# A change to a kernel

A Trainium2 kernel in raw Bass. Each change is traced through the code before it is run; then its result is given, and at the end why.

## The inputs

From the reference program:

~~~python
D_MODEL = 1024
BATCH = 1
SEQ = 512
DEPTH = 2
HEAD_DIM = 64
NSA_HEADS = 8
NSA_KV_GROUPS = 1
NSA_HPG = NSA_HEADS // NSA_KV_GROUPS
SB_HEADS = 4
SB_HEAD_DIM = 128
ROPE_THETA = 500000.0
ROT_DIM = HEAD_DIM // 4
CMP_BLOCK = 32
CMP_STRIDE = 16
CMP_HIDDEN = 256
SEL_BLOCK = 64
SEL_TOP_N = 8
WINDOW = 512
Q_BLOCK = 128
D_FF = 4 * D_MODEL
RMS_EPS = 1e-6
NSA_W = NSA_HEADS * HEAD_DIM
KV_W = NSA_KV_GROUPS * HEAD_DIM
SB_W = SB_HEADS * SB_HEAD_DIM
IN_W = NSA_W + 6 * KV_W + 3 * NSA_HEADS + 3 * SB_W + 2 * D_MODEL
GRID_W = 64
CTX_LEN = 256
N_MIXERS = 2
D_FF_2 = 4 * D_MODEL
N_MOD = 6
NORM_EPS = 1e-6
MLA_HEADS = 8
MLA_NOPE = 128
MLA_ROPE = 64
MLA_V = 128
MLA_Q_RANK = 384
MLA_KV_RANK = 256
ROPE_BASE = 10000.0
GLA_HEADS = 4
GLA_DK = D_MODEL // 2 // GLA_HEADS
GLA_DV = D_MODEL // GLA_HEADS
GLA_GATE_RANK = 16
GLA_TAU = 16.0
GLA_CHUNK = 64
_drawn_inputs = setup_inputs
def setup_inputs(seed=0):
    out = dict(first_inputs(seed))
    for name, value in second_inputs(seed + 1).items():
        if name != "x":
            out[name + "_2"] = value
    return out
def setup_inputs(seed=0):
    import zlib
    import numpy as np
    out = dict(_drawn_inputs(seed))
    spreads = {}
    factors = {'ctx_2': 2.671,
     'norm_g_2': 5.792,
     'mla_g_q_2': 8.0,
     'mla_g_kv_2': 8.0,
     'gla_b_gate_2': 6.349,
     'gla_g_o_2': 8.0}
    for name, (base, spread) in spreads.items():
        noise = np.random.default_rng([zlib.crc32(name.encode()), seed]).standard_normal(out[name].shape)
        drawn = base * np.exp(spread * noise) if base else spread * noise
        out[name] = jnp.asarray(drawn.astype(out[name].dtype))
    for name, factor in factors.items():
        out[name] = (out[name] * factor).astype(out[name].dtype)
    return out
~~~

## The kernel

This version passes the check below. Parts that the changes do not touch are left out, as marked.

~~~python
from contextlib import ExitStack, contextmanager
import numpy as np
import concourse.bass as bass
from concourse import mybir
F32 = mybir.dt.float32
F32R = mybir.dt.float32r
I32 = mybir.dt.int32
U32 = mybir.dt.uint32
ALU = mybir.AluOpType
ACT = mybir.ActivationFunctionType
AX_X = mybir.AxisListType.X
P = 128
D = 1024
KT = D // P
SEQ = 512
CTX = 256
TOK = SEQ + CTX
DEPTH = 2
UNIT = 2048
# ... lines 20 to 28 left out
UNITS_QKV = 10
UNITS_CMP = 4
UNITS_MERGE = 12
UNITS_OUT = 4
FF_GROUPS = 8
UNITS_FF = 4 * FF_GROUPS
UNITS_1 = UNITS_QKV + UNITS_MERGE + UNITS_OUT + UNITS_FF
ADA_TURNS = 6 * DEPTH
# ... lines 37 to 42 left out
CH = 64
# ... lines 44 to 71 left out
    return np.concatenate([t[n] for n in CONSTS], 1).astype(np.float32)
# ... lines 73 to 78 left out
    tok = np.arange(SEQ)
# ... lines 80 to 89 left out
class Bag:
    pass
def load_unit(sp, k, n, src, width=UNIT, it=0, per=0):
    if n >= 2:
        sp.wait_ge(k.w_hi, n - 1 + per * it)
        sp.wait_ge(k.w_lo, n - 1 + per * it)
    sp.dma_start(k.raw[:, n % 2, 0:width], src).then_inc(k.w_loaded[n % 2], 16)
def split_hi(act, k, n, used=None, width=UNIT, it=0, per=0):
    act.wait_ge(k.w_loaded[n % 2], 16 * (n // 2 + 1) + 8 * per * it)
    if used is not None:
        act.wait_ge(*used)
    act.activation(k.whi[:, n % 2, 0:width], k.raw[:, n % 2, 0:width], ACT.Copy).then_inc(k.w_hi, 1)
def split_lo(dve, k, n, width=UNIT, it=0, per=0):
    dve.wait_ge(k.w_hi, n + 1 + per * it)
    dve.tensor_tensor(k.wlo[:, n % 2, 0:width], k.raw[:, n % 2, 0:width],
                      k.whi[:, n % 2, 0:width].bitcast(F32), ALU.subtract).then_inc(k.w_lo, 1)
def unit_ready(pe, k, n, it=0, per=0):
    pe.wait_ge(k.w_lo, n + 1 + per * it)
def mm3(pe, outs, whi, wlo, xs, start, stop):
    for c, (out, (xhi, xlo)) in enumerate(zip(outs, xs)):
        pe.matmul(out, whi, xhi, start=start, stop=False)
        pe.matmul(out, whi, xlo, start=False, stop=False)
# ... lines 112 to 119 left out
def dense_tile(pe, k, outs, w_tiles, x_hi, x_lo, tok, x_wait=None, rows=None):
    for i in rows or range(len(w_tiles)):
        whi, wlo = w_tiles[i]
        if x_wait is not None:
# ... lines 124 to 127 left out
def unit_tiles(k, n, off, kt, cols, m):
    out = []
    for i in range(kt):
        a = off + i * cols + m * P
        out.append((k.whi[:, n % 2, a:a + P], k.wlo[:, n % 2, a:a + P]))
    return out
def keep_busy(pe, k, count, bank=4):
    for _ in range(count):
# ... lines 136 to 146 stand in the diff
        self.stat = k.ps[:, 3584:3584 + self.nt]
    def at(self, it):
        return Norm(self.k, self.name, self.src, self.kt, self.tok, self.bank, it, self.sems)
    def act_square(self, act, t):
        k, tok = self.k, self.tok
        if t >= 2:
            act.wait_ge(self.summed, t - 1 + self.kt * self.it)
        act.activation(k.sqt[:, t % 2, 0:tok], self.src[:, t, 0:tok], ACT.Square,
                       scale=float((self.kt * P) ** -0.5)).then_inc(self.squared, 1)
# ... lines 156 to 162 stand in the diff
        for t in range(self.kt):
            if before is not None:
                before(act, t)
            self.act_square(act, t)
            if t == 0:
                self.act_table(act)
        self.act_root(act)
    def pe_add(self, pe, t):
        k = self.k
        pe.wait_ge(self.squared, t + 1 + self.kt * self.it)
        for c0, w in chunks(self.tok):
            last = pe.matmul(self.sums[:, c0:c0 + w], k.c["ones"], k.sqt[:, t % 2, c0:c0 + w],
                             start=t == 0, stop=t == self.kt - 1)
        last.then_inc(self.summed, 1)
    def act_square_behind(self, act, t):
        k, tok = self.k, self.tok
        if t >= 2:
            act.wait_ge(self.gathered, max(1, t - 2))
        act.activation(k.sqt[:, t % 2, 0:tok], self.src[:, t, 0:tok], ACT.Square,
                       scale=float((self.kt * P) ** -0.5)).then_inc(self.squared, 1)
    def dve_gather(self, dve, t):
        k, tok = self.k, self.tok
# ... lines 185 to 187 left out
        dve.wait_ge(self.squared, t + 1)
        if t >= 2:
# ... lines 190 to 195 stand in the diff
        keep_busy(pe, k, 3 * self.nt // 2, 1 if self.tok == SEQ else 3)
        pe.wait_ge(self.gathered, self.kt - 1)
        for c0, w in chunks(self.tok):
            last = pe.matmul(self.sums[:, c0:c0 + w], k.c["ones"], k.acc[:, c0:c0 + w], start=True, stop=True)
        last.then_inc(self.summed, self.kt)
    def pe_all(self, pe, before=5):
        keep_busy(pe, self.k, before * self.pause, self.free)
        for t in range(self.kt):
            self.pe_add(pe, t)
        self.pe_spread(pe)
    def pe_spread(self, pe):
# ... lines 207 to 218 left out
    def dve_all(self, dve):
        k = self.k
        dve.wait_ge(self.column, 1 + self.it)
        dve.reciprocal(k.nst[:, 0:self.nt], self.stat).then_inc(self.inverse, 1)
        dve.wait_ge(self.inverse, 1 + self.it)
        for j in range(self.nt):
            dve.tensor_scalar(k.diag[:, j * P:(j + 1) * P], k.c["ident"], k.nst[:, j:j + 1], None,
                              ALU.mult).then_inc(self.diag, 1)
        dve.wait_ge(self.spread, 1 + self.it)
class Normed:
    def __init__(self, k, name, norm, hi, lo, parts):
        self.k, self.norm, self.hi, self.lo, self.parts = k, norm, hi, lo, parts
        self.scaled, self.hi_done, self.lo_done = [k.sem(f"{name}_{s}") for s in ("scaled", "hi_done", "lo_done")]
    def dve(self, dve):
        k, n = self.k, self.norm
        kt = n.kt
        np_ = len(self.parts)
        def lo(t):
            dve.wait_ge(self.hi_done, np_ * (t + 1))
            for c0, w, scale, shift in self.parts:
                src = k.sqt[:, t % 2, c0:c0 + w]
                hi = self.hi[:, t, c0:c0 + w].bitcast(F32)
                dst = self.lo[:, t, c0:c0 + w]
                if shift is None:
                    dve.tensor_tensor(dst, src, hi, ALU.subtract).then_inc(self.lo_done, 1)
# ... lines 244 to 246 left out
        for t in range(kt):
            if t >= 2:
                dve.wait_ge(self.lo_done, np_ * (t - 1))
            for c0, w, scale, shift in self.parts:
                dve.scalar_tensor_tensor(k.sqt[:, t % 2, c0:c0 + w], n.src[:, t, c0:c0 + w],
                                         scale[:, t:t + 1], n.rb[:, c0:c0 + w], ALU.mult,
                                         ALU.mult).then_inc(self.scaled, 1)
# ... lines 254 to 256 left out
    def act(self, act):
        k, n = self.k, self.norm
        np_ = len(self.parts)
        for t in range(n.kt):
            act.wait_ge(self.scaled, np_ * (t + 1))
            for c0, w, scale, shift in self.parts:
                act.activation(self.hi[:, t, c0:c0 + w], k.sqt[:, t % 2, c0:c0 + w], ACT.Identity,
                               bias=0.0 if shift is None else shift[:, t:t + 1]).then_inc(self.hi_done, 1)
    def pe_wait(self, pe, t):
        pe.wait_ge(self.lo_done, len(self.parts) * (t + 1))
class Residual:
    def __init__(self, k, name, norm, x, parts):
        self.k, self.norm, self.x, self.parts = k, norm, x, parts
        self.scaled, self.even, self.odd = [k.sem(f"{name}_{s}") for s in ("scaled", "even", "odd")]
    def add(self, e, t, sem):
        n = self.norm
        e.wait_ge(self.scaled, len(self.parts) * (t + 1))
        e.tensor_tensor(self.x[:, t, 0:n.tok], self.x[:, t, 0:n.tok], n.src[:, t, 0:n.tok], ALU.add).then_inc(sem, 1)
    def dve(self, dve):
        n = self.norm
        for t in range(n.kt):
            for c0, w, scale in self.parts:
                dve.scalar_tensor_tensor(n.src[:, t, c0:c0 + w], n.src[:, t, c0:c0 + w], scale[:, t:t + 1],
                                         n.rb[:, c0:c0 + w], ALU.mult, ALU.mult).then_inc(self.scaled, 1)
# ... lines 281 to 285 left out
    def wait(self, e, t):
        e.wait_ge(self.odd if t % 2 else self.even, t // 2 + 1)
def split_first(dve, k, n, count=2, width=UNIT):
    for m in range(n, n + count):
        dve.wait_ge(k.w_loaded[m % 2], 16 * (m // 2 + 1))
        dve.tensor_copy(k.whi[:, m % 2, 0:width], k.raw[:, m % 2, 0:width]).then_inc(k.w_hi, 1)
    for m in range(n, n + count):
        split_lo(dve, k, m, width)
def first_tiles(pe, k, n, cols, count, tok, x_wait, ready):
# ... lines 295 to 297 left out
    for i in range(KT):
        x_wait(i)
        xs = [(k.hhi[:, i, c0:c0 + cw], k.hlo[:, i, c0:c0 + cw]) for c0, cw in chunks(tok)]
        for j in range(count):
# ... lines 302 to 323 stand in the diff
            for u in range(1, UNITS_QKV):
                n = n0 + u
                unit_ready(pe, k, n)
                if u < UNITS_QKV - 2:
# ... lines 328 to 334 left out
                else:
                    for t in range(QT):
# ... lines 337 to 341 left out
                                       [w], i == 0, i == KT - 1)
                        last.then_inc(ready, 1)
# ... lines 344 to 358 stand in the diff
                nonlocal j
                act.wait_ge(ready, j + 1)
                for i, (dst, rows, cols) in enumerate(pairs):
# ... lines 362 to 389 left out
def stage_rope(nc, k, b):
    turned, half1, half2, rotated = k.sem("rope_turned"), k.sem("rope_cos"), k.sem("rope_sin"), k.sem("rope_done")
    gated, flipped = k.sem("gate_sigmoid"), k.sem("value_flipped")
    srcs = [b.q[:, i, :] for i in range(4)] + [b.kk[:, i, :] for i in range(2)]
    dsts = [b.qr[:, i, :] for i in range(4)] + [b.kr[:, i, :] for i in range(2)]
    b.cw_loaded, b.small_loaded = [k.sem(f"cmp_w_loaded{u}") for u in range(4)], k.sem("cmp_small_loaded")
    with nc.Block() as block:
        @block.sync
        def _(sp):
            for u in range(2):
                sp.dma_start(b.cw[:, u, :], b.cw_src[u]).then_inc(b.cw_loaded[u], 16)
            for c in range(2):
                for r in range(2 if c == 0 else 1):
                    sp.dma_start(b.w2[:, c, :, 64 * r:64 * r + 64],
                                 b.w2_src[c].rearrange("(h p) n -> p h n", p=P)).then_inc(b.small_loaded, 16)
                sp.dma_start(b.pe[:, c, :], b.pe_src[c]).then_inc(b.small_loaded, 16)
# ... lines 406 to 418 left out
        def _(pool):
            for i, src in enumerate(srcs):
                if i >= 2:
                    pool.wait_ge(rotated, i - 1)
                pool.tensor_tensor(k.sqt[:, i % 2, 0:SEQ], src, b.cos, ALU.mult).then_inc(half1, 1)
# ... lines 424 to 434 left out
        def _(act):
            act.activation(b.gate_t[0:24, :], b.gate_t[0:24, :], ACT.Sigmoid).then_inc(gated, 1)
            act.wait_ge(flipped, QT)
            act.activation(b.v[:, :, :].rearrange("p a b -> p (a b)"), k.ps[:, 3072:3584], ACT.Copy)
            act.wait_ge(flipped, 2 * QT)
            act.activation(b.gate[:, :, :].rearrange("p a b -> p (a b)"), k.ps[:, 3584:3584 + 96], ACT.Copy)
# ... lines 441 to 604 left out
def stage_causal_attention(nc, k, b):
# ... lines 606 to 609 left out
    SCORES, FLIPS, VALUES = 0, 3 * 512, 6 * 512
# ... lines 611 to 620 left out
    with nc.Block() as block:
        @block.tensor
        def _(pe):
# ... lines 624 to 642 left out
            def values(u, part):
                h, br, j = u // 2, u % 2, QT - 1 - part
                bank = VALUES + (h % 2) * 512
# ... lines 646 to 671 left out
        def _(dve):
# ... lines 673 to 687 left out
            def head_low(h):
                bank, rows = VALUES + (h % 2) * 512, slice(64 * (h % 2), 64 * (h % 2) + 64)
# ... lines 690 to 706 left out
        def _(pool):
            for i in range(STEPS):
                u, h, br, t = at_step(i)
                p = b.p[:, i % P_RING, 0:(t + 1) * P]
                pool.wait_ge(s["inverted"], i + 1)
                pool.tensor_scalar(p, p, stat(i, 2), b.gate[:, t, 3 * h + 1 + br:3 * h + 2 + br], ALU.mult,
                                   ALU.mult).then_inc(s["scaled"], 1)
        @block.scalar
        def _(act):
# ... lines 716 to 731 left out
            def head_high(h):
                bank, rows = VALUES + (h % 2) * 512, slice(64 * (h % 2), 64 * (h % 2) + 64)
# ... lines 734 to 753 left out
        def _(sp):
            for n in range(n0, n0 + 2):
                load_unit(sp, k, n, stream(n))
# ... lines 757 to 797 left out
        def _(pe):
            pe.wait_ge(s["staged"], 1)
            for j in order:
                pe.matmul(k.ps[:, j * 512:j * 512 + SEQ - j * P], b.kst[:, j * P:(j + 1) * P],
                          b.sbq[:, 0, j * P:SEQ], start=True, stop=True).then_inc(s["scored"], 1)
            with pe.Fori(0, SBH - 1) as it:
                head(pe, it, False)
            head(pe, SBH - 1, True)
# ... lines 806 to 850 left out
        def _(act):
            stage_keys(act, 0)
            with act.Fori(0, SBH - 1) as it:
                head_a(act, it, False)
            head_a(act, SBH - 1, True)
# ... lines 856 to 862 left out
        def _(sp):
            with sp.Fori(0, TURNS) as it:
                for u in range(per):
                    load_unit(sp, k, n0 + u + 2, stream(n0 + u + 2 + per * it), it=it, per=per)
# ... lines 867 to 953 left out
def stage_project(nc, k, name, stream, n0, xhi, xlo, y, tok, last_unit, y_norm, split=0, pause=8):
# ... lines 955 to 958 left out
        def _(sp):
            for n in range(n0 + 2, min(n0 + 4 + 2, last_unit)):
                load_unit(sp, k, n, stream(n))
# ... lines 962 to 974 left out
        def _(dve):
            for u in range(split, 2):
                split_lo(dve, k, n0 + u)
            for j in range(KT):
                y_norm.dve_gather(dve, j)
                if j % 2 and j // 2 + 2 < 5:
                    split_lo(dve, k, n0 + j // 2 + 2)
# ... lines 982 to 995 left out
def stage_mlp(nc, k, name, stream, n0, y, hid_hi, hid_lo, tok, post, pre, last_unit, y_norm, post_norm=None,
# ... lines 997 to 999 left out
    if ada:
        loaded = [k.sem(f"{name}_ada_loaded{i}") for i in range(KT)]
# ... lines 1002 to 1004 left out
    res = Residual(k, f"{name}_r", n_post, k.x, post)
# ... lines 1006 to 1011 left out
    with nc.Block() as block:
# ... lines 1013 to 1101 left out
        def _(act):
# ... lines 1103 to 1108 left out
            def scale_rows(it, j):
# ... lines 1110 to 1112 left out
                dst = ada.scaled[:, j % 2, :] if j else ada.context
# ... lines 1114 to 1152 left out
        def _(dve):
# ... lines 1154 to 1158 left out
            def latent_rows(it, j):
                dve.wait_ge(loaded[j], 16 * (it + 1))
                if j:
                    dve.wait_ge(m["latent"], KT * it + j)
                    dve.scalar_tensor_tensor(ada.latent, ada.raw[j], k.cv[:, j, 0:1], ada.latent, ALU.mult,
                                             ALU.add).then_inc(m["latent"], 1)
                else:
                    dve.wait_ge(m["summed"], it)
                    dve.tensor_scalar(ada.latent, ada.raw[0], k.cv[:, 0, 0:1], None, ALU.mult).then_inc(m["latent"], 1)
            def group(it, first, last_group):
                for j in range(T1):
                    dve.wait_ge(s["relu"], T1 * it + j + 1)
                    relu, sq = k.sqt[:, j % 2, 0:tok], squares[j % 2][:, 0:tok]
                    dve.tensor_tensor(sq, relu, relu, ALU.mult).then_inc(s["squared"], 1)
                    dve.wait_ge(s["squared"], T1 * it + j + 1)
# ... lines 1174 to 1180 left out
                for j in range(T2):
# ... lines 1182 to 1186 left out
                    else:
                        dve.tensor_tensor(y[:, j, 0:tok], src, y[:, j, 0:tok], ALU.add).then_inc(s["added"], 1)
# ... lines 1189 to 1194 left out
                if last_group:
                    y_norm.dve_gather(dve, T2 - 1)
            group(0, True, False)
            with dve.Fori(1, FF_GROUPS - 1) as it:
# ... lines 1199 to 1228 stand in the diff
    c1 = float(np.float32(6.28125))
    c2 = float(np.round((two_pi - c1) * 2 ** 21) / 2 ** 21)
    c3 = float(np.float32(two_pi - c1 - c2))
    with nc.Block() as block:
        @block.sync
        def _(sp):
            sp.dma_start(b.pos_i, positions.partition_broadcast(P)).then_inc(loaded, 16)
# ... lines 1236 to 1242 stand in the diff
            def link(ins):
                nonlocal n
# ... lines 1245 to 1248 left out
            dve.wait_ge(loaded, 32)
            link(dve.tensor_copy(turns, b.pos_i))
            link(dve.tensor_scalar(ang, turns, b.inv, None, ALU.mult))
            for i, (dst, shift) in enumerate(((b.sin, 0.0), (b.cos, float(np.pi / 2)))):
# ... lines 1253 to 1255 left out
                link(dve.scalar_tensor_tensor(dst, turns, -c1, ang, ALU.mult, ALU.add))
                link(dve.scalar_tensor_tensor(dst, turns, -c2, dst, ALU.mult, ALU.add))
                link(dve.scalar_tensor_tensor(dst, turns, -c3, dst, ALU.mult, ALU.add))
# ... lines 1259 to 1264 stand in the diff
            act.activation(b.sin, b.sin, ACT.Sin)
            act.activation(b.cos, b.cos, ACT.Sin)
# ... lines 1267 to 1298 stand in the diff
        if c0 < tok:
# ... lines 1300 to 1307 stand in the diff
    with nc.Block() as block:
        @block.sync
# ... lines 1310 to 1318 stand in the diff
                if j % per == 0:
                    unit_ready(pe, k, n0 + j // per)
                if j >= ring:
                    pe.wait_ge(taken, j - ring + 1)
                _, outs = tile_out(k, j % ring, tok)
                last = dense_tile(pe, k, outs, unit_tiles(k, n0 + j // per, 0, KT, cols, j % per), k.hhi, k.hlo, tok)
# ... lines 1325 to 1338 stand in the diff
                base, _ = tile_out(k, j % ring, tok)
                act.activation(out[:, j, 0:tok], k.ps[:, base:base + tok], ACT.Copy).then_inc(taken, 1)
                if j % per == per - 1 and j // per + 2 < n_units:
# ... lines 1342 to 1344 left out
    norm = Norm(k, f"{name}_n", src, kt, TOK, 5)
# ... lines 1346 to 1348 left out
        def _(pe):
            norm.pe_all(pe)
        @block.vector
        def _(dve):
            norm.dve_all(dve)
            normed.dve(dve)
        @block.scalar
        def _(act):
            norm.act_all(act)
            normed.act(act)
def mla_weights_hi(act, k, b, n):
    act.wait_ge(k.w_loaded[n % 2], 16 * (n // 2 + 1))
    act.activation(b.mwhi, b.mraw, ACT.Copy).then_inc(k.w_hi, 1)
def mla_weights_lo(dve, k, b, n):
    dve.wait_ge(k.w_hi, n + 1)
    dve.tensor_tensor(b.mwlo, b.mraw, b.mwhi.bitcast(F32), ALU.subtract).then_inc(k.w_lo, 1)
def stage_key_rope_values(nc, k, b, src, stream, n0):
    halves, added, rounded = k.sem("kr_halves"), k.sem("kr_added"), k.sem("kr_hi")
    ready, hi_done, taken = k.sem("values_ready"), k.sem("values_hi"), k.sem("values_taken")
# ... lines 1368 to 1370 left out
    with nc.Block() as block:
        @block.sync
        def _(sp):
            sp.wait_ge(k.w_lo, n0)
            sp.dma_start(b.mraw, stream(n0 + 1)[:, 0:MLA_U]).then_inc(k.w_loaded[(n0 + 1) % 2], 16)
# ... lines 1376 to 1425 left out
def stage_latent_attention(nc, k, b, stream, n0):
# ... lines 1427 to 1433 left out
    FLIPS, VALUES = 2048, 3072
# ... lines 1435 to 1472 left out
    def turned(i):
        _, w = keys(i % U)
        cols = slice((i % 2) * P, (i % 2) * P + P)
# ... lines 1476 to 1479 left out
        def _(sp):
            for h in range(1, MH):
                sp.wait_ge(k.w_lo, n0 + h)
                sp.dma_start(b.mraw, stream(n0 + h)[:, 0:MLA_U]).then_inc(k.w_loaded[(n0 + h) % 2], 16)
            sp.wait_ge(s["scored"], STEPS)
            for n in range(n0 + MH, n0 + MH + 2):
                load_unit(sp, k, n, stream(n))
# ... lines 1487 to 1622 left out
        def _(pool):
            for i in range(STEPS):
                p = probs(i)
                pool.wait_ge(s["inverted"], i + 1)
                pool.tensor_scalar(p, p, stat(i, 2), k.c["ones"][:, 0:1], ALU.mult, ALU.mult).then_inc(s["scaled"], 1)
# ... lines 1628 to 1685 left out
def stage_gla_heads(nc, k, b, a, stream, n0):
# ... lines 1687 to 1706 left out
    with nc.Block() as block:
        @block.sync
        def _(sp):
            with sp.Fori(0, GH) as it:
                sp.wait_ge(s["biased"], 2 * it)
                sp.dma_start(b.w2s, a["gla_w2"][it]).then_inc(s["small"], 16)
                sp.dma_start(b.bias, a["gla_b"][it]).then_inc(s["small"], 16)
                for u in range(4):
                    load_unit(sp, k, n0 + u + 2, stream(n0 + u + 2 + 4 * it), it=it, per=4)
# ... lines 1716 to 1803 left out
        def _(pool):
            pool.memset(b.y, 0.0).then_inc(s["zeroed"], 1)
            with pool.Fori(0, GH) as it:
                for d in range(2):
                    pool.wait_ge(s["decays"], 2 * it + d + 1)
                    pool.wait_ge(s["taken_k"], it + 1)
                    pool.tensor_tensor(tail[d], tail[d], b.k, ALU.mult).then_inc(s["tilted_p"], 1)
# ... lines 1811 to 1884 left out
        def _(dve):
            split_lo(dve, k, n0)
            split_lo(dve, k, n0 + 1)
            with dve.Fori(0, GH - 1) as it:
                turn_v(dve, it, False)
            turn_v(dve, GH - 1, True)
# ... lines 1891 to 1895 left out
        def turn_a(act, it, last_turn):
# ... lines 1897 to 1903 left out
            for d in range(2):
                act.wait_ge(s["biased"], 2 * it + d + 1)
                act.activation(tail[d], g[d], ACT.Abs).then_inc(s["absd"], 1)
            for d in range(2):
                act.wait_ge(s["absd"], 2 * it + d + 1)
                act.activation(tail[d], tail[d], ACT.Exp, scale=-1.0).then_inc(s["exp1"], 1)
# ... lines 1910 to 1913 left out
            for d in range(2):
                act.wait_ge(s["ends"], 2 * it + d + 1)
                cols = chunked(cum[d])[:, :, CH - 1]
# ... lines 1917 to 1920 left out
                act.activation(b.kt[:, d, :], src, ACT.Exp, scale=-inv_tau).then_inc(s["decays"], 1)
# ... lines 1922 to 1932 left out
            act.wait_ge(s["summed"], it + 1)
# ... lines 1934 to 1946 left out
        def _(act):
            split_hi(act, k, n0)
            split_hi(act, k, n0 + 1)
            with act.Fori(0, GH - 1) as it:
# ... lines 1951 to 1967 stand in the diff
    b.ckv_hi, b.ckv_lo = at("ckv_hi", [P, 2, TOK], F32R, 132), at("ckv_lo", [P, 2, TOK], F32R, 138)
# ... lines 1969 to 1972 left out
    b.sets = [[at(f"{name}_{i}", [P, TOK], F32R, 144 + 15 * i + 3 * j)
               for j, name in enumerate(("qn_hi", "qn_lo", "kn_hi", "kn_lo", "q_rope"))] for i in range(2)]
# ... lines 1975 to 1986 stand in the diff
        n = stage_latent_attention(nc, k, b, stream, n)
        rings(k, "rest", 175)
        n = stage_project(nc, k, "mla_o", stream, n, k.hhi, k.hlo, y, TOK, UNITS_2, mla_norm, pause=14)
# ... lines 1990 to 1996 stand in the diff
    c.lr = low[:, 0, :]
    c.q, c.k, c.v = at("gla_q", [P, SEQ], F32, 117), at("gla_k", [P, TOK], F32, 119), at("gla_v", [P, 6, 256], F32, 122)
    c.sr, c.ke, c.of = at("silu_r", [P, 2, SEQ], F32, 128), at("k_end", [P, 2, TOK], F32, 132), at("gla_o", [P, 2, SEQ], F32, 132)
    c.qt, c.kt = at("q_tilt", [P, 2, SEQ], F32, 138), at("k_tilt", [P, 2, SEQ], F32, 142)
    c.o_hi, c.o_lo = at("gla_o_hi", [P, 2, SEQ], F32R, 138), at("gla_o_lo", [P, 2, SEQ], F32R, 142)
    c.ket, c.state = at("k_end_t", [P, 2, 6, P], F32, 146), at("state", [P, 2, 2, 256], F32, 152)
# ... lines 2003 to 2009 stand in the diff
        @block.vector
        def _(dve):
            dve.memset(c.reset, 1.0).then_inc(r_set, 1)
            dve.wait_ge(r_set, 1)
            dve.memset(c.reset.rearrange("p (c i) -> p c i", i=CH)[:, :, 0:1], 0.0)
    n = stage_gla_heads(nc, k, c, a, stream, n)
    hid_hi, hid_lo = at("hid_hi3", [P, 4, SEQ], F32R, 114), at("hid_lo3", [P, 4, SEQ], F32R, 122)
    y_norm = Norm(k, "mlp1_norm", c.y, KT, SEQ, 5)
# ... lines 2018 to 2020 left out
def second_arrays(g, a):
# ... lines 2022 to 2046 left out
    for h in range(GH):
        out.append(np.concatenate([units(w[:, P * h:P * (h + 1)], KT, P, 1) for w in (wq, wk)], 2))
        out.append(units(wv[:, 256 * h:256 * (h + 1)], KT, 256, 1))
# ... lines 2050 to 2057 stand in the diff
        low[:, 32 * d:32 * d + 16] = w2[d].reshape(16, GH, P).transpose(1, 0, 2)
# ... lines 2059 to 2075 stand in the diff
    b.qr, b.kr = at("qr", [P, 4, SEQ], F32, 141), at("kr", [P, 2, SEQ], F32, 149)
    b.v, b.gate = at("v", [P, QT, P], F32, 153), at("gate", [P, QT, 24], F32, 155)
# ... lines 2078 to 2093 left out
    b.sp, b.tot, b.a = at("sp", [P, QT, SEQ], F32, 121), at("tot", [P, QT + 1, SEQ], F32, 129), at("sba", [P, QT, SEQ], F32, 139)
# ... lines 2095 to 2100 left out
    for kb in (145, 191):
        raw = at(f"ada_raw{kb}", [P, KT // 2, ADA_W], F32, kb)
        ada.raw = [*ada.raw, *(raw[:, i, :] for i in range(KT // 2))]
    ada.latent, ada.context = at("ada_latent", [P, ADA_W], F32, 177), at("ada_context", [P, ADA_W], F32, 180)
# ... lines 2105 to 2119 stand in the diff
        stage_causal_attention(nc, k, b)
# ... lines 2121 to 2132 stand in the diff
        k.scope = (es, [])
        def sem(name):
            stack, sems = k.scope
            sems.append(stack.enter_context(nc.semaphore(name)))
            return sems[-1]
        @contextmanager
        def sem_scope(*more):
            outer = k.scope
            with ExitStack() as stack:
                k.scope = (stack, [])
                yield
                with nc.Block() as block:
# ... lines 2145 to 2152 stand in the diff
        k.ps = es.enter_context(nc.psum_tensor("ps", [P, 4096], F32))[:]
# ... lines 2154 to 2160 stand in the diff
        k.x = at("x", [P, KT, TOK], F32, 7)
        k.raw = at("w_raw", [P, 2, UNIT], F32, 31)
        k.sqt, k.acc, k.diag = at("sq", [P, 2, TOK], F32, 47), at("acc", [P, TOK], F32, 53), at("diag", [P, TOK], F32, 56)
# ... lines 2164 to 2171 stand in the diff
            def _(sp):
                sp.dma_start(a["out"], k.x[:, :, 0:SEQ]).then_inc(stored, 16)
                sp.wait_ge(stored, 16)
# ... lines 2175 to 2186 left out
def stream_1(w_in, w_nsa_o, w_sb_o, w_out, w_ff1, w_ff2):
    pad = np.zeros((D, 104), w_in.dtype)
    qkv = np.concatenate([w_in[:, :920], pad, w_in[:, 920:2456]], 1)
# ... lines 2190 to 2199 left out
def host_arrays(i):
# ... lines 2201 to 2203 left out
    a["ctx"] = feature_major(g["ctx_2"][0])
# ... lines 2205 to 2215 stand in the diff
def kernel(**inputs):
    import concourse.bacc as _bacc
# ... lines 2218 to 2226 left out
~~~

## The check

Each version is built for the chip and then run in the instruction-level simulator with its race detector on. The run must end, and the outputs must be finite and agree with the reference within bounds. A version can fail by a data race, a semaphore race, a deadlock, NaN or inf, wrong values, a read of memory that it has not written, or a refusal by the build. The simulator fills memory that was never written with NaN and refuses most reads of bytes that still belong to an earlier tile.

## Change 1, to the kernel above

~~~diff
--- before.py
+++ after.py
@@ -136,11 +136,11 @@
         pe.matmul(k.ps[:, bank * 512:bank * 512 + P], k.c["ones"], k.c["ident"], start=True, stop=True)
 class Norm:
     NAMES = ("squared", "summed", "root", "column", "inverse", "diag", "spread", "gathered")
-    def __init__(self, k, name, src, kt, tok, bank, it=0, sems=None):
+    def __init__(self, k, name, src, kt, tok, bank, it=0, sems=None, adds=None):
         self.k, self.src, self.kt, self.tok, self.bank, self.it = k, src, kt, tok, bank, it
         self.nt = tok // P
         self.free, self.pause = 3, bank != 6
-        self.name = name
+        self.name, self.adds = name, adds or kt
         self.sems = sems or [k.sem(f"{name}_{s}") for s in self.NAMES]
         self.squared, self.summed, self.root, self.column, self.inverse, self.diag, self.spread, self.gathered = self.sems
         self.sums = self.rb = k.ps[:, bank * 512:bank * 512 + tok]
@@ -156,7 +156,7 @@
     def act_table(self, act):
         act.activation(self.k.tiny, self.k.c["ones"][:, 0:1], ACT.Sqrt)
     def act_root(self, act):
-        act.wait_ge(self.summed, self.kt * (self.it + 1))
+        act.wait_ge(self.summed, self.adds * (self.it + 1))
         act.activation(self.k.root[:, 0:self.tok], self.sums[0:1, :], ACT.Sqrt,
                        bias=self.k.c["eps"][0:1, 0:1]).then_inc(self.root, 1)
     def act_all(self, act, before=None):
@@ -190,6 +190,32 @@
             dve.wait_ge(self.gathered, t - 1)
         dve.tensor_tensor(acc, k.sqt[:, 0, 0:tok] if t == 1 else acc, k.sqt[:, t % 2, 0:tok],
                           ALU.add).then_inc(self.gathered, 1)
+    def act_square_cols(self, act, i, t, c0, w):
+        k = self.k
+        if i >= 2:
+            act.wait_ge(self.summed, i - 1)
+        act.activation(k.sqt[:, i % 2, c0:c0 + w], self.src[:, t, c0:c0 + w], ACT.Square,
+                       scale=float((self.kt * P) ** -0.5)).then_inc(self.squared, 1)
+    def pe_add_cols(self, pe, i, t, c0, w):
+        k = self.k
+        pe.wait_ge(self.squared, i + 1)
+        pe.matmul(self.sums[:, c0:c0 + w], k.c["ones"], k.sqt[:, i % 2, c0:c0 + w],
+                  start=t == 0, stop=t == self.kt - 1).then_inc(self.summed, 1)
+    def act_context_first(self, act, before=None):
+        for t in range(self.kt):
+            self.act_square_cols(act, t, t, SEQ, CTX)
+        for t in range(self.kt):
+            if before is not None:
+                before(act, t)
+            self.act_square_cols(act, self.kt + t, t, 0, SEQ)
+        self.act_root(act)
+    def pe_context_first(self, pe):
+        for t in range(self.kt):
+            self.pe_add_cols(pe, t, t, SEQ, CTX)
+        keep_busy(pe, self.k, 6, self.free)
+        for t in range(self.kt):
+            self.pe_add_cols(pe, self.kt + t, t, 0, SEQ)
+        self.pe_spread(pe)
     def pe_sum(self, pe):
         k = self.k
         pe.wait_ge(self.gathered, self.kt - 3)
@@ -302,22 +328,21 @@
             last = mm3(pe, outs[j], *w[j][i], xs, i == 0, i == KT - 1)
             if i == KT - 1:
                 last.then_inc(ready, 1)
-def stage_qkv(nc, k, b, stream, first_unit):
-    norm = Norm(k, "n1", k.x, KT, SEQ, 5)
+def stage_qkv(nc, k, b, stream, first_unit, norm):
     normed = Normed(k, "h1", norm, k.hhi, k.hlo, [(0, SEQ, b.g[:, 0, :], None)])
     ready, taken = k.sem("qkv_ready"), k.sem("qkv_taken")
     ring, tiles = 4, 2 * UNITS_QKV - 4 + 2 * QT
     n0 = first_unit
-    g_loaded = k.sem("g_loaded")
+    g_taken = k.sem("g_taken")
     with nc.Block() as block:
         @block.sync
         def _(sp):
-            sp.dma_start(b.g, b.g_src).then_inc(g_loaded, 16)
-            for n in range(n0, n0 + UNITS_QKV):
+            for n in range(n0 + 2, n0 + UNITS_QKV):
                 load_unit(sp, k, n, stream(n))
+            for sem in norm.sems:
+                sp.sem_clear(sem)
         @block.tensor
         def _(pe):
-            norm.pe_all(pe)
             unit_ready(pe, k, n0)
             first_tiles(pe, k, n0, 256, 2, SEQ, lambda i: normed.pe_wait(pe, i), ready)
             j = 2
@@ -344,15 +369,13 @@
                         j += 1
         @block.vector
         def _(dve):
-            split_first(dve, k, n0)
-            norm.dve_all(dve)
-            dve.wait_ge(g_loaded, 16)
+            dve.tensor_copy(b.g, b.g_next).then_inc(g_taken, 1)
+            dve.wait_ge(g_taken, 1)
             normed.dve(dve)
             for u in range(2, UNITS_QKV):
                 split_lo(dve, k, n0 + u)
         @block.scalar
         def _(act):
-            norm.act_all(act)
             normed.act(act)
             j = 0
             def out(pairs, scale=1.0):
@@ -1199,30 +1222,41 @@
                 group(it, False, False)
             group(FF_GROUPS - 1, False, True)
     return last_u
-def stage_residual(nc, k, name, y, tok, post, y_norm=None):
-    norm = y_norm or Norm(k, f"{name}_p", y, KT, tok, 5)
+def stage_residual(nc, k, name, y, tok, post, norm, next_norm=None, next_unit=None, prefetch=None):
     res = Residual(k, f"{name}_r", norm, k.x, post)
     with nc.Block() as block:
+        if prefetch is not None:
+            @block.sync
+            def _(sp):
+                prefetch(sp)
         @block.tensor
         def _(pe):
-            if y_norm is None:
-                norm.pe_all(pe)
-            else:
-                norm.pe_spread(pe)
+            norm.pe_spread(pe)
+            if next_unit is not None:
+                next_norm.pe_context_first(pe)
+            elif next_norm is not None:
+                next_norm.pe_all(pe)
         @block.scalar
         def _(act):
-            if y_norm is None:
-                norm.act_all(act)
-            else:
-                norm.act_root(act)
+            norm.act_root(act)
+            if next_unit is not None:
+                next_norm.act_context_first(act, res.wait)
+                split_hi(act, k, next_unit + 1)
+            elif next_norm is not None:
+                next_norm.act_all(act, res.wait)
         @block.vector
         def _(dve):
             norm.dve_all(dve)
             res.dve(dve)
+            if next_unit is not None:
+                split_first(dve, k, next_unit, 1)
+                split_lo(dve, k, next_unit + 1)
+            if next_norm is not None:
+                next_norm.dve_all(dve)
         @block.gpsimd
         def _(pool):
             res.pool(pool)
-def stage_rope_tables(nc, k, b, positions, inv_freq, inputs):
+def stage_rope_tables(nc, k, b, positions, inv_freq, inputs, norm, stream):
     loaded, chain, sined = k.sem("rt_loaded"), k.sem("rt_chain"), k.sem("rt_sin")
     inputs_loaded, silu = k.sem("inputs_loaded"), k.sem("silu_done")
     two_pi = 2 * np.pi
@@ -1236,7 +1270,12 @@
             sp.dma_start(b.inv, inv_freq).then_inc(loaded, 16)
             for dst, src in inputs:
                 sp.dma_start(dst, src).then_inc(inputs_loaded, 16)
+            for n in range(2):
+                load_unit(sp, k, n, stream(n))
             sp.wait_ge(inputs_loaded, 16 * len(inputs))
+        @block.tensor
+        def _(pe):
+            norm.pe_context_first(pe)
         @block.vector
         def _(dve):
             n = 0
@@ -1259,6 +1298,8 @@
                 link(dve.tensor_scalar(dst, dst, shift, None, ALU.add))
                 link(dve.tensor_scalar(dst, dst, float(np.float32(np.pi)) , -float(np.float32(np.pi)), ALU.min, ALU.max))
             dve.sem_inc(sined, 1)
+            split_first(dve, k, 0)
+            norm.dve_all(dve)
         @block.scalar
         def _(act):
             act.wait_ge(sined, 1)
@@ -1267,32 +1308,23 @@
             act.wait_ge(inputs_loaded, 16 * len(inputs))
             act.activation(k.cv, k.cv, ACT.Silu).then_inc(silu, 1)
             act.wait_ge(silu, 1)
+            norm.act_table(act)
+            norm.act_context_first(act)
 U_DOWN, U_GATE = 3, 1
 U_GLA = 4
 UNITS_2 = U_DOWN + 1 + MH + 4 + UNITS_FF + U_GATE + U_GLA * GH + UNITS_FF
 MLA_SCALE = float(192 ** -0.5)
-def stage_modulation(nc, k, b, a, stream):
-    loaded, biased, scales = k.sem("mod_loaded"), k.sem("mod_biased"), k.sem("mod_scales")
-    with nc.Block() as block:
-        @block.sync
-        def _(sp):
-            for dst, src in ((b.ada_b, a["ada_b"]), (b.g, a["norm_g2"]), (b.axial, a["axial"]), (b.g_q, a["g_q"]),
-                             (b.g_kv, a["g_kv"]), (b.g_o, a["g_o"])):
-                sp.dma_start(dst, src).then_inc(loaded, 16)
-            load_unit(sp, k, 0, stream(0))
-            load_unit(sp, k, 1, stream(1))
-        @block.vector
-        def _(dve):
-            dve.wait_ge(loaded, 96)
-            dve.tensor_tensor(b.mod, b.mod, b.ada_b.unsqueeze(3).to_broadcast([P, ADA_TURNS, KT, 2]),
-                              ALU.add).then_inc(biased, 1)
-            dve.wait_ge(biased, 1)
-            for l in range(DEPTH):
-                for j, (m, plus) in enumerate(((1, 1.0), (2, 0.0), (4, 1.0), (5, 0.0))):
-                    g = b.g[:, l, j, :].unsqueeze(2).to_broadcast([P, KT, 2])
-                    dve.scalar_tensor_tensor(b.sc[:, 4 * l + j, :, :], b.mod[:, 6 * l + m, :, :], plus, g, ALU.add,
-                                             ALU.mult).then_inc(scales, 1)
-            dve.wait_ge(scales, 4 * DEPTH)
+def modulation(dve, k, b):
+    biased, scales = k.sem("mod_biased"), k.sem("mod_scales")
+    dve.tensor_tensor(b.mod, b.mod, b.ada_b.unsqueeze(3).to_broadcast([P, ADA_TURNS, KT, 2]),
+                      ALU.add).then_inc(biased, 1)
+    dve.wait_ge(biased, 1)
+    for l in range(DEPTH):
+        for j, (m, plus) in enumerate(((1, 1.0), (2, 0.0), (4, 1.0), (5, 0.0))):
+            g = b.g[:, l, j, :].unsqueeze(2).to_broadcast([P, KT, 2])
+            dve.scalar_tensor_tensor(b.sc[:, 4 * l + j, :, :], b.mod[:, 6 * l + m, :, :], plus, g, ALU.add,
+                                     ALU.mult).then_inc(scales, 1)
+    dve.wait_ge(scales, 4 * DEPTH)
 def parts_of(b, layer, norm, tok, shift=None):
     out = []
     for v, (c0, w) in enumerate(((0, SEQ), (SEQ, CTX))):
@@ -1300,8 +1332,7 @@
             part = (c0, w, b.sc[:, 4 * layer + norm, :, v])
             out.append(part if shift is None else part + (b.mod[:, 6 * layer + shift, :, v],))
     return out
-def stage_norm_dense(nc, k, name, stream, n0, n_units, width, cols, out, tok, parts, after=2):
-    norm = Norm(k, f"{name}_n", k.x, KT, tok, 5)
+def stage_norm_dense(nc, k, name, stream, n0, n_units, width, cols, out, tok, parts, norm, split=0, after=2, before=None):
     normed = Normed(k, f"{name}_h", norm, k.hhi, k.hlo, parts)
     ready, taken = k.sem(f"{name}_ready"), k.sem(f"{name}_taken")
     ring, per = 4, cols // P
@@ -1310,9 +1341,10 @@
         def _(sp):
             for n in range(n0 + 2, n0 + n_units + after):
                 load_unit(sp, k, n, stream(n))
+            for sem in norm.sems:
+                sp.sem_clear(sem)
         @block.tensor
         def _(pe):
-            norm.pe_all(pe)
             unit_ready(pe, k, n0)
             first_tiles(pe, k, n0, cols, per, tok, lambda i: normed.pe_wait(pe, i), ready)
             for j in range(per, n_units * per):
@@ -1325,14 +1357,15 @@
                 last.then_inc(ready, 1)
         @block.vector
         def _(dve):
-            split_first(dve, k, n0, min(n_units, 2), width)
-            norm.dve_all(dve)
+            if before is not None:
+                before(dve)
+            if split < min(n_units, 2):
+                split_first(dve, k, n0 + split, min(n_units, 2) - split, width)
             normed.dve(dve)
             for u in range(2, n_units):
                 split_lo(dve, k, n0 + u, width)
         @block.scalar
         def _(act):
-            norm.act_all(act)
             normed.act(act)
             for j in range(n_units * per):
                 act.wait_ge(ready, j + 1)
@@ -1951,17 +1984,13 @@
                 turn_a(act, it, False)
             turn_a(act, GH - 1, True)
     return n0 + U_GLA * GH
-def second_block(nc, k, a):
+def second_block(nc, k, a, b):
     at = k.at
-    b = Bag()
-    stream = lambda n: a["stream2"][n]
+    stream = lambda n: a["stream"][DEPTH * UNITS_1 + n]
     k.hhi, k.hlo = at("h_hi_2", [P, KT, TOK], F32R, 60), at("h_lo_2", [P, KT, TOK], F32R, 84)
-    b.axial = at("axial", [P, TOK], F32, 108)
     b.mod = k.mod.rearrange("p (l t v) -> p l t v", t=KT, v=2)
     b.sc = at("norm_scales", [P, 4 * DEPTH, KT, 2], F32, 112.75)
-    b.g_q, b.g_kv, b.g_o = at("g_q", [P, 3], F32, 113.25), at("g_kv", [P, 2], F32, 113.3125), at("g_o", [P, 2], F32, 113.375)
     b.st = at("mla_stat", [P, 8, 3], F32, 113.5)
-    b.ada_b, b.g = at("ada_b", [P, ADA_TURNS, KT], F32, 117), at("norm_g2", [P, DEPTH, 4, KT], F32, 118)
     y = at("y2", [P, KT, TOK], F32, 151)
     down = at("mla_down", [P, 6, TOK], F32, 151)
     b.cq_hi, b.cq_lo = at("cq_hi", [P, 3, TOK], F32R, 114), at("cq_lo", [P, 3, TOK], F32R, 123)
@@ -1975,12 +2004,13 @@
     b.pt = [[at(f"mla_pt_{part}{i}", [P, TOK // P, 256], F32R, 183 + 12 * i + 6 * j) for j, part in enumerate(("hi", "lo"))]
             for i in range(2)]
     hid_hi, hid_lo = at("hid_hi2", [P, 4, TOK], F32R, 127), at("hid_lo2", [P, 4, TOK], F32R, 139)
-    rings(k, "second", 175)
-    mla_norm, mlp_norm = Norm(k, "mla_norm", y, KT, TOK, 1), Norm(k, "mlp0_norm", y, KT, TOK, 5)
-    stage_modulation(nc, k, b, a, stream)
+    rings(k, "qkv", 175)
+    mla_norm, mlp_norm = Norm(k, "mla_norm", y, KT, TOK, 1), Norm(k, "mlp0_norm", y, KT, TOK, 1)
+    gate_norm = Norm(k, "gate_norm", k.x, KT, TOK, 5)
     n = 0
     with k.sem_scope():
-        n = stage_norm_dense(nc, k, "down", stream, n, U_DOWN, UNIT, 256, down, TOK, parts_of(b, 0, 0, TOK, 0), 1)
+        n = stage_norm_dense(nc, k, "down", stream, n, U_DOWN, UNIT, 256, down, TOK, parts_of(b, 0, 0, TOK, 0), k.x_norm, 2, 1,
+                             lambda dve: modulation(dve, k, b))
         stage_norm(nc, k, "cq", down[:, 0:3, :], 3, b.cq_hi, b.cq_lo, b.g_q)
         stage_norm(nc, k, "ckv", down[:, 3:5, :], 2, b.ckv_hi, b.ckv_lo, b.g_kv)
         n = stage_key_rope_values(nc, k, b, down[:, 5, :], stream, n)
@@ -1990,7 +2020,7 @@
     with k.sem_scope():
         n = stage_mlp(nc, k, "mlp0", stream, n, y, hid_hi, hid_lo, TOK, parts_of(b, 0, 1, TOK), parts_of(b, 0, 2, TOK, 3), UNITS_2,
                       mlp_norm, mla_norm)
-        stage_residual(nc, k, "mlp0r", y, TOK, parts_of(b, 0, 3, TOK), mlp_norm)
+        stage_residual(nc, k, "mlp0r", y, TOK, parts_of(b, 0, 3, TOK), mlp_norm, gate_norm)
     c = Bag()
     c.g_o = b.g_o
     low = at("gate_low", [P, 1, TOK], F32, 114)
@@ -2003,7 +2033,7 @@
     c.reset, c.y = at("chunk_reset", [P, TOK], F32, 156), at("y3", [P, KT, SEQ], F32, 159)
     c.w2s, c.bias, c.decay = at("gate2", [64, P], F32, 59.25), at("gate_bias", [P, 2], F32, 59.8125), at("decay", [P, 2, 12], F32, 59.875)
     n = stage_norm_dense(nc, k, "gate1", stream, n, U_GATE, 1024, P, low, TOK,
-                         parts_of(b, 1, 0, TOK, 0))
+                         parts_of(b, 1, 0, TOK, 0), gate_norm)
     c.o_norm = Norm(k, "o_norm", k.ps[:, 2048:3072].rearrange("p (t q) -> p t q", q=SEQ), 2, SEQ, 6)
     r_set = k.sem("reset_set")
     with nc.Block() as block:
@@ -2050,8 +2080,9 @@
         out.append(units(wr[:, 256 * h:256 * (h + 1)], KT, 256, 1))
         out.append(units(wo[256 * h:256 * (h + 1)], 2, 1024, 1))
     out.append(mlp_units(g["mlp_w1_2"][1], g["mlp_w2_2"][1]))
-    a["stream2"] = np.concatenate(out)
-    assert a["stream2"].shape == (UNITS_2, P, UNIT)
+    out = np.concatenate(out)
+    assert out.shape == (UNITS_2, P, UNIT)
+    a["stream"] = np.concatenate([a["stream"], out])
     w2 = g["gla_w_gate2_2"][0]
     low = np.zeros((GH, 64, P), w2.dtype)
     for d in range(2):
@@ -2059,17 +2090,25 @@
     a["gla_w2"] = low
     a["gla_b"] = np.ascontiguousarray(g["gla_b_gate_2"][0].reshape(2, GH, P).transpose(1, 2, 0))
 def rings(k, sec, kb):
-    k.whi = k.at(f"w_hi_{sec}", [P, 2, UNIT], F32R, kb)
-    k.wlo = k.at(f"w_lo_{sec}", [P, 2, UNIT], F32R, kb + 16)
+    if sec not in k.rings:
+        k.rings[sec] = (k.at(f"w_hi_{sec}", [P, 2, UNIT], F32R, kb), k.at(f"w_lo_{sec}", [P, 2, UNIT], F32R, kb + 16))
+    k.whi, k.wlo = k.rings[sec]
 def first_block(nc, k, a):
     at = k.at
     b = Bag()
     k.hhi, k.hlo = at("h_hi_1", [P, KT, SEQ], F32R, 60), at("h_lo_1", [P, KT, SEQ], F32R, 76)
     b.cos, b.sin = at("rope_cos", [P, SEQ], F32, 92), at("rope_sin", [P, SEQ], F32, 94)
     b.g, b.inv = at("norm_g1", [P, 4, KT], F32, 96), at("rope_inv", [P, 1], F32, 96.25)
+    b.g_next = at("norm_g_next", [P, 4, KT], F32, 96.5)
+    k.x_norm = Norm(k, "x_norm", k.x, KT, TOK, 5, adds=2 * KT)
+    small_loaded = k.sem("small_loaded")
+    rings(k, "qkv", 175)
+    second = Bag()
+    second_tables(k, second)
     b.pos_i = at("positions_i", [P, SEQ], I32, 97)
     stage_rope_tables(nc, k, b, a["positions"], a["inv_freq"],
-                      [(k.x[:, :, 0:SEQ], a["x"]), (k.x[:, :, SEQ:TOK], a["ctx"]), (k.consts, a["consts"]), (k.cv, a["cvec"])])
+                      [(k.x[:, :, 0:SEQ], a["x"]), (k.x[:, :, SEQ:TOK], a["ctx"]), (k.consts, a["consts"]), (k.cv, a["cvec"]), (b.g_next, a["norm_g"][0])],
+                      k.x_norm, lambda n: a["stream"][n])
     b.sbq, b.sbk, b.sbv = at("sbq", [P, 4, SEQ], F32, 97), at("sbk", [P, 4, SEQ], F32, 105), at("sbv", [P, QT, 512], F32, 113)
     b.q, b.kk, b.vv = at("q", [P, 4, SEQ], F32, 121), at("kk", [P, 2, SEQ], F32, 129), at("vv", [P, SEQ], F32, 133)
     b.kv_cmp, b.gate_t = at("kv_cmp", [P, 2, SEQ], F32, 135), at("gate_t", [24, SEQ], F32, 139)
@@ -2105,15 +2144,14 @@
     ada.scaled = at("ada_scaled", [P, 2, ADA_W], F32, 183)
     y = at("y1", [P, KT, SEQ], F32, 161)
     hid_hi, hid_lo = at("hid_hi1", [P, 4, SEQ], F32R, 129), at("hid_lo1", [P, 4, SEQ], F32R, 137)
-    with nc.Fori(0, DEPTH) as layer, k.sem_scope(*k.w_loaded, k.w_hi, k.w_lo):
-        stream = lambda n: a["stream1"][layer, n]
+    with nc.Fori(0, DEPTH) as layer, k.sem_scope():
+        stream = lambda n: a["stream"][layer * UNITS_1 + n]
         ada.layer, ada.src = layer, lambda n: a["ada_w"][layer, n]
-        b.g_src = a["norm_g"][layer]
         b.w2_src = [a["cmp_w2"][layer, c] for c in range(2)]
         b.cw_src = [a["cmp_w1"][layer, u] for u in range(UNITS_CMP)]
         b.pe_src = [a["cmp_pe"][layer, c] for c in range(2)]
         rings(k, "qkv", 175)
-        n = stage_qkv(nc, k, b, stream, 0)
+        n = stage_qkv(nc, k, b, stream, 0, k.x_norm)
         stage_rope(nc, k, b)
         stage_compress(nc, k, b)
         stage_cmp_attention(nc, k, b)
@@ -2121,12 +2159,32 @@
         stage_stick_breaking(nc, k, b, stream, n)
         rings(k, "mix", 97)
         n = stage_merge(nc, k, b, stream, n)
-        wo_norm, ff_norm = Norm(k, "wo_norm", y, KT, SEQ, 4), Norm(k, "ff_norm", y, KT, SEQ, 5)
+        wo_norm, ff_norm = Norm(k, "wo_norm", y, KT, SEQ, 4), Norm(k, "ff_norm", y, KT, SEQ, 4)
         n = stage_project(nc, k, "wo", stream, n, b.mhi, b.mlo, y, SEQ, UNITS_1, wo_norm, 1)
         n = stage_mlp(nc, k, "ff", stream, n, y, hid_hi, hid_lo, SEQ,
                       [(0, SEQ, b.g[:, 1, :])], [(0, SEQ, b.g[:, 2, :], None)], UNITS_1, ff_norm, wo_norm, ada)
         assert n == UNITS_1
-        stage_residual(nc, k, "ffr", y, SEQ, [(0, SEQ, b.g[:, 3, :])], ff_norm)
+        finished = [sem for sem in k.scope[1] if sem not in ff_norm.sems]
+        def prefetch(sp):
+            for sem in (*k.w_loaded, k.w_hi, k.w_lo):
+                sp.sem_clear(sem)
+            for i in range(2):
+                load_unit(sp, k, i, a["stream"][(layer + 1) * UNITS_1 + i])
+            loads = [(b.g_next, a["norm_g"][layer + 1]), (second.ada_b, a["ada_b"]), (second.g, a["norm_g2"]),
+                     (second.axial, a["axial"]), (second.g_q, a["g_q"]), (second.g_kv, a["g_kv"]), (second.g_o, a["g_o"])]
+            for dst, src in loads:
+                sp.dma_start(dst, src).then_inc(small_loaded, 16)
+            k.clear(sp, finished)
+            sp.wait_ge(small_loaded, 16 * len(loads))
+            sp.sem_clear(small_loaded)
+        rings(k, "qkv", 175)
+        stage_residual(nc, k, "ffr", y, SEQ, [(0, SEQ, b.g[:, 3, :])], ff_norm, k.x_norm, 0, prefetch)
+    return second
+def second_tables(k, b):
+    at = k.at
+    b.axial = at("axial", [P, TOK], F32, 108)
+    b.g_q, b.g_kv, b.g_o = at("g_q", [P, 3], F32, 113.25), at("g_kv", [P, 2], F32, 113.3125), at("g_o", [P, 2], F32, 113.375)
+    b.ada_b, b.g = at("ada_b", [P, ADA_TURNS, KT], F32, 117), at("norm_g2", [P, DEPTH, 4, KT], F32, 118)
 def build(nc, a):
     with ExitStack() as es:
         k = Bag()
@@ -2145,8 +2203,15 @@
                     @block.sync
                     def _(sp):
                         for s in [*k.scope[1], *more]:
-                            sp.sem_clear(s)
+                            if s not in cleared:
+                                sp.sem_clear(s)
                 k.scope = outer
+        cleared = []
+        def clear(sp, sems):
+            for s in sems:
+                sp.sem_clear(s)
+            cleared.extend(sems)
+        k.clear = clear
         k.sem, k.sem_scope = sem, sem_scope
         k.w_loaded = [sem(f"w_loaded{i}") for i in range(2)]
         k.w_hi, k.w_lo = sem("w_hi"), sem("w_lo")
@@ -2154,7 +2219,7 @@
         origin = -(-nc.sbuf_base // 32) * 32
         def at(name, shape, dt, kb):
             return nc.alloc_sbuf_tensor_at(name, shape, dt, offset=origin + int(kb * 1024))[:]
-        k.at = at
+        k.at, k.rings = at, {}
         k.consts = consts = at("consts", [P, len(CONSTS) * P], F32, 0)
         k.c = {n: consts[:, i * P:(i + 1) * P] for i, n in enumerate(CONSTS)}
         k.c["eps"] = k.c["small"][:, 0:1]
@@ -2164,8 +2229,8 @@
         k.nst, k.root = at("norm_stat", [P, 8], F32, 59), k.acc[0:1, :]
         k.tiny = at("tiny", [P, 1], F32, 207.75)
         k.cv, k.mod = at("cvec", [P, KT, 2], F32, 59.25), at("mod", [P, ADA_TURNS * KT * 2], F32, 207)
-        first_block(nc, k, a)
-        second_block(nc, k, a)
+        second = first_block(nc, k, a)
+        second_block(nc, k, a, second)
         stored = sem("stored")
         with nc.Block() as block:
             @block.sync
@@ -2205,11 +2270,12 @@
     a["positions"] = np.ascontiguousarray(g["positions"][0])
     a["consts"] = const_table()
     a["inv_freq"] = inv_freq_column()
-    a["norm_g"] = np.ascontiguousarray(g["norm_g"].reshape(DEPTH, 4, KT, P).transpose(0, 3, 1, 2))
+    norm_g = g["norm_g"].reshape(DEPTH, 4, KT, P).transpose(0, 3, 1, 2)
+    a["norm_g"] = np.concatenate([norm_g, np.zeros_like(norm_g[:1])])
     a["cmp_pe"] = np.ascontiguousarray(g["cmp_pe"].reshape(DEPTH, 2, 16, P).transpose(0, 1, 3, 2))
     a["cmp_w1"] = g["cmp_w1"].reshape(DEPTH, UNITS_CMP, 8, P, 256).transpose(0, 1, 3, 2, 4).reshape(DEPTH, UNITS_CMP, P, UNIT)
     a["cmp_w2"] = g["cmp_w2"]
-    a["stream1"] = np.stack([stream_1(*(g[n][l] for n in ("w_in", "w_nsa_o", "w_sb_o", "w_out", "w_ff1", "w_ff2")))
+    a["stream"] = np.concatenate([stream_1(*(g[n][l] for n in ("w_in", "w_nsa_o", "w_sb_o", "w_out", "w_ff1", "w_ff2")))
                              for l in range(DEPTH)])
     second_arrays(g, a)
     return a
~~~

### Trace

1. Hunks in order.
- `Norm` gains `adds`; `act_root` waits `adds*(it+1)`.
- New `act_square_cols`, `pe_add_cols`, `act_context_first` and `pe_context_first` use `k.sqt`, `sums`, `squared` and `summed`.
- `stage_qkv` receives a finished norm, loads from unit 2, clears `norm.sems` on SP, and copies `b.g_next` to `b.g`.
- `stage_residual` always takes a norm and can run the next norm, a `prefetch`, and the splits of units 0 and 1.
- `stage_rope_tables` loads units 0 and 1, splits them and runs `x_norm`.
- `stage_modulation` becomes `modulation` on Vector inside "down". `stage_norm_dense` receives its norm and clears its semaphores.
- `second_block` uses ring "qkv" at 175 KiB, `mlp_norm` at bank 1 and `gate_norm` at bank 5. The streams are joined and `rings` caches handles.
- `first_block` adds `g_next` at 96.5, `x_norm` and `second_tables`. `ff_norm` moves to bank 4. The weight semaphores are cleared in `prefetch`. `clear` records early clears. `norm_g` gains a zero row.

2. Does the context-first sum count correctly? i=0..7 squares columns 512:768 and i=8..15 columns 0:512. At i=0 and 1 ACT has no wait; at i=2 it waits `summed` >= 1, so slot 0 has been read; at i=8, `summed` >= 7; at i=15, `summed` >= 14. PE gives 16 increments and `adds=2*KT` is 16, so `act_root` is met. Columns 512:768 lie at PSUM 3072..3328 (bank 6), and 0:512 at 2560..3072 (bank 5). Each t==0 start therefore clears its own bank, and the two groups do not touch. `gate_norm` takes `pe_all` with 8 increments and default `adds` 8. The counts agree.

3. Rope tables: are constants ready for PE? Its first instruction waits `squared` >= 1, and ACT squares only after `inputs_loaded` reaches `16 * len(inputs)`. x and consts have landed by then. `keep_busy` follows eight such waits. Units 0 and 1 fill `k.raw` at 31..47, and `split_first` waits 16 on each `w_loaded`. Whether `turns` or `ang` lives in `k.raw` is in left-out lines.

4. Clearing `norm.sems` in `stage_qkv`: `Normed.dve` waits `hi_done` and `lo_done`, `Normed.act` waits `scaled`, and `pe_wait` waits `lo_done`. None belongs to the norm, and the norm's block has ended. "down" and "gate1" follow the same shape.

5. PSUM moves. `ff_norm` at bank 4 covers columns 2048..2560, and `x_norm` covers banks 5 and 6. DVE reads `n.rb` in bank 4 while PE writes 6, then 3 (`self.free`), then 5: distinct banks. `mlp_norm` uses banks 1 and 2 against `gate_norm` at 5 and 6. Inside the MLP, `pe_sum` writes sums only after `wait_ge(self.gathered, self.kt - 1)`, when all tiles have been taken out. The statistics share bank 7, but `x_norm`'s need its root, which follows all additions and hence the first `dve_all`. The ada bank is in left-out lines.

6. Shared scratch in "ffr": `k.root` is rewritten only after `summed` 16, and PE reaches those additions after `norm.pe_spread`. `k.diag` is rewritten after DVE's wait on `spread`. For x, ACT calls `res.wait` per tile before squaring 0:SEQ, and context columns are outside `0:n.tok`. These are ordered.

7. Do the weight semaphores behave in "ffr"? SP runs `for sem in (*k.w_loaded, k.w_hi, k.w_lo): sp.sem_clear(sem)`. In the same Block DVE waits `w_loaded[0]` >= 16 in `split_first(dve, k, 0, 1)` and ACT waits `w_loaded[1]` >= 16 in `split_hi(act, k, 1)`. With UNITS_1 = 10+12+4+32 = 58, each load semaphore enters near 16*29 = 464. DVE's path there passes waits on `column`, `inverse`, `spread` and `scaled`, fed by PE, ACT and DVE; none comes from SP. The clear is unordered with the wait, and a late SP would let the stale 464 pass. In ordinary timing SP clears first, many steps before DVE arrives, and the increments that meet the wait come from a DMA issued after the clear. This is a semaphore hazard that a detector may or may not name.

8. Which bytes do the early splits write? Just before the stage, `rings(k, "qkv", 175)` sets `k.whi` to 175..191 KiB and `k.wlo` to 191..207. `y1` is `[P, KT, SEQ]` F32 at 161: 8 * 2 KiB = 16 KiB, so 161..177. Tile t begins at 161 + 2t, and tile 7 is 175..177. `k.whi[:, 0, :]` is 175..183. The first 2 KiB of unit 0's high part are therefore y tile 7.

9. Is y tile 7 finished with at that write? In `Residual`, DVE scales `n.src[:, t]` in place, and `add` then reads it. `wait` takes `self.odd if t % 2`, and the stage gives Pool its own `res.pool(pool)`, so the natural reading is that odd tiles are added by Pool and even ones by DVE; the bodies are in left-out lines. Pool's trips are t=1, 3, 5, 7; the last waits `scaled` >= 8, then reads `y[:, 7, 0:512]` and raises `odd` to 4. `scaled` reaches 8 with DVE's final scaling.

10. What holds DVE back afterwards? `split_first(dve, k, 0, 1)` waits only `w_loaded[0]`, then runs `dve.tensor_copy(k.whi[:, 0, 0:width], ...)`. The printed code gives DVE no wait on `odd`. ACT does wait `odd` 4 through `res.wait(act, 7)`, but the DVE copy needs nothing from ACT; `split_lo(dve, k, 0)` needs only `w_hi` 1, which that copy gives. So Pool's read of 175..177 and DVE's write of 175..183 are unordered. In layer 0 the load was issued at the block's start, so it has probably landed and DVE reaches the copy as Pool begins tile 7. If the write won, x tile 7 would add raw weights.

11. Other overlaps: ACT's `whi[:, 1]` is 183..191, clear of y. The prefetched tables at 108..118.4 lie in the "mix" ring 97..129, whose users ended with the MLP. `g_next` at 96.5..96.625 is clear of `b.inv` at 96.25 and `pos_i` at 97, and its consumer `stage_qkv` is in another block. `k.clear(sp, finished)` excludes `ff_norm.sems`, and the residual's own semaphores are made later, so no wait in this block uses them.

12. Later parts: stream index `(layer+1)*UNITS_1 + i` gives 58, 59 and then 116, 117, the second block's start. `norm_g[2]` exists as the zero row. `modulation` waits 8 scales before `normed.dve`; ACT's shift read follows `scaled`, so it is ordered too.

13. Weighing: the context-first arithmetic, banks and stream indices hold. At least two faults stand, both in "ffr", already on layer 0. The write of `whi` unit 0 over y tile 7 beside Pool's last add lacks an order on every schedule, given the odd/even division. The clear of `w_loaded` beside DVE's wait comes slightly earlier, but is usually resolved by timing and by the post-clear DMA. The forecast is a data race on SBUF 175..177 KiB, with a semaphore race as the nearest alternative.

Verdict before the run: it fails with a data race (chance of passing: 7 in 100).

### Result

The version failed with a semaphore race.

~~~text
SemaphoreRace: DVE (I-6716) waits for semaphore $100 w_loaded0 >= 16 but is not ordered after SP (I-6415) (cleared it to 0), which can make it false again: on hardware the wait may pass before that, after it, or never.
~~~

## Trying a fix

Step 7 found this fault: I-6415 is SP's `sp.sem_clear(sem)` in `prefetch`, I-6716 DVE's `w_loaded0 >= 16` wait in `split_first`. A repair must order the clear before both engines' weight waits; a Block ahead of `stage_residual` serves all four semaphores.

~~~diff
--- before.py
+++ after.py
@@ -1242,5 +1242,5 @@
             if next_unit is not None:
                 next_norm.act_context_first(act, res.wait)
-                split_hi(act, k, next_unit + 1)
+                split_hi(act, k, next_unit + 1, (k.w_hi, next_unit + 1))
             elif next_norm is not None:
                 next_norm.act_all(act, res.wait)
@@ -1250,4 +1250,5 @@
             res.dve(dve)
             if next_unit is not None:
+                res.wait(dve, KT - 1)
                 split_first(dve, k, next_unit, 1)
                 split_lo(dve, k, next_unit + 1)
@@ -2166,7 +2167,10 @@
         assert n == UNITS_1
         finished = [sem for sem in k.scope[1] if sem not in ff_norm.sems]
+        with nc.Block() as block:
+            @block.sync
+            def _(sp):
+                for sem in (*k.w_loaded, k.w_hi, k.w_lo):
+                    sp.sem_clear(sem)
         def prefetch(sp):
-            for sem in (*k.w_loaded, k.w_hi, k.w_lo):
-                sp.sem_clear(sem)
             for i in range(2):
                 load_unit(sp, k, i, a["stream"][(layer + 1) * UNITS_1 + i])
~~~

The Block's end orders the clears before every weight wait. Two hidden faults close too: DVE waits `odd` 4 before `whi` covers y tile 7, likely Pool's last read, and ACT waits `w_hi` 1, so its increment cannot stand in for DVE's copy in `split_lo`. No wait forms a cycle: the copy needs neither ACT's split nor the next norm. The second block, `cleared` membership and left-out lines remain the risk; a pass is likelier than not. Chance of passing: 77 in 100.

The patched version passed the check.

The run confirms the new Block as a cure: its end orders the clears before the weight waits; the patched version was not run on a chip. The Block holds all engines, more than DVE and ACT need, and gives up the clears' overlap with "ffr". The waits on `w_hi` and `odd` were not tested alone; the `odd` reading guesses at the left-out even/odd split.

## Why change 1 failed

The rule comes from the message: a wait and a clear that can make it false again must be ordered. A wait that is meant for increments made after the clear, as here, must come after the clear. Before change 1, `k.sem_scope(*k.w_loaded, k.w_hi, k.w_lo)` cleared these semaphores in a Block of its own after the layer's work.

A chip can be harmed: with a late SP, DVE would split old bytes of `k.raw`, and the clear could erase `w_hi` increments, leaving later waits unmet (not run).

The trace in hindsight. Step 7 found the exact pair, then weakened it with "a detector may or may not name" and an argument from usual timing. Step 13 ranked it second on the same ground. Step 7's own finding, that no DVE wait on that path comes from SP, already met the definition of a semaphore race.

Step 10 has an incomplete line: `split_lo(dve, k, 0)` "needs only `w_hi` 1, which that copy gives". ACT's `split_hi(act, k, next_unit + 1)` also raises `w_hi`, and nothing in the failing version orders it after DVE's copy, so either increment can meet that wait. The patched version makes ACT's increment follow the one that DVE's wait counts.

Step 11 gives the end of the prefetched tables as 118.4 KiB; `norm_g2` is 256 bytes at 118, so they end at 118.25, and its conclusion stands.

The suspected fault of steps 8 to 10, `whi` unit 0 over y tile 7, was not reported by the failing run, which named only the semaphore. The patched version orders it with `res.wait(dve, KT - 1)`; its pass neither proves nor refutes that suspicion.

To carry over. When a semaphore clear moves from a Block of its own into one where other engines wait on that semaphore, look for an order between the clear and each such wait: the clear first where the wait is for increments made after it, the wait first where it is for earlier ones. Likely timing does not supply that order. Where two engines raise the same semaphore, check that each increment that a wait does not count is ordered after that wait or after the increments that it counts.
